# A change to a kernel

A Trainium2 kernel in Tile for eight cores. Each change is traced through the code before it is run; then its result is given, and at the end why.

## The inputs

From the reference program:

~~~python
D_MODEL = 2048
BATCH = 1
SEQ = 512
DEPTH = 1
CHUNK = 64
Q_BLOCK = 128
SB_HEADS = 8
SB_HEAD_DIM = 128
SB_WIDTH = SB_HEADS * SB_HEAD_DIM
SGU_GROUPS = 8
SGU_GROUP_DIM = 128
SGU_WIDTH = SGU_GROUPS * SGU_GROUP_DIM
SGU_LEN = 128
D_FF = 4 * D_MODEL
IN_COLS = 3 * SB_WIDTH + 2 * SGU_WIDTH + 2 * D_MODEL
EPS = 1e-6
kernel_name = "hybrid_stickbreak_sgu_block"
_drawn_inputs = setup_float32
def setup_float32(seed: int = 0) -> dict:
    key = jax.random.key(0)
    ks = jax.random.split(key, 16)
    f32 = jnp.float32
    nrm = lambda k, shape, s: jax.random.normal(k, shape, f32) * s
    return {
        "x": nrm(ks[0], (BATCH, SEQ, D_MODEL), 1.0),
        "g_mix": 1.0 + nrm(ks[1], (DEPTH, D_MODEL), 0.05),
        "w_in": nrm(ks[2], (DEPTH, D_MODEL, IN_COLS), D_MODEL ** -0.5),
        "g_q": 1.0 + nrm(ks[3], (DEPTH, SB_HEADS, SB_HEAD_DIM), 0.05),
        "g_k": 1.0 + nrm(ks[4], (DEPTH, SB_HEADS, SB_HEAD_DIM), 0.05),
        "sgu_ln_g": 1.0 + nrm(ks[5], (DEPTH, SGU_WIDTH), 0.05),
        "sgu_ln_b": nrm(ks[6], (DEPTH, SGU_WIDTH), 0.02),
        "w_spatial": nrm(ks[7], (DEPTH, SGU_GROUPS, SGU_LEN, SGU_LEN), SGU_LEN ** -0.5),
        "b_spatial": 1.0 + nrm(ks[8], (DEPTH, SGU_GROUPS, SGU_LEN), 0.05),
        "w_oa": nrm(ks[9], (DEPTH, SB_WIDTH, D_MODEL), SB_WIDTH ** -0.5),
        "w_ob": nrm(ks[10], (DEPTH, SGU_WIDTH, D_MODEL), SGU_WIDTH ** -0.5),
        "w_out": nrm(ks[11], (DEPTH, D_MODEL, D_MODEL), D_MODEL ** -0.5),
        "g_ff": 1.0 + nrm(ks[12], (DEPTH, D_MODEL), 0.05),
        "w_ff1": nrm(ks[13], (DEPTH, D_MODEL, D_FF), D_MODEL ** -0.5),
        "w_ff2": nrm(ks[14], (DEPTH, D_FF, D_MODEL), D_FF ** -0.5),
    }
def setup_float32(seed=0):
    import zlib
    import numpy as np
    out = dict(_drawn_inputs(seed))
    spreads = {}
    factors = {'g_q': 7.947, 'g_k': 7.617, 'sgu_ln_g': 3.799, 'sgu_ln_b': 8.0, 'b_spatial': 3.626}
    for name, (base, spread) in spreads.items():
        noise = np.random.default_rng([zlib.crc32(name.encode()), seed]).standard_normal(out[name].shape)
        drawn = base * np.exp(spread * noise) if base else spread * noise
        out[name] = __import__('jax').numpy.asarray(drawn.astype(out[name].dtype))
    for name, factor in factors.items():
        out[name] = (out[name] * factor).astype(out[name].dtype)
    return out
def setup_inputs():
    return {k: jnp.asarray(v).astype(jnp.bfloat16) for k, v in setup_float32(0).items()}
~~~

## The kernel

This version passes the check below.

~~~python
import concourse.bass as bass
from concourse import mybir
BF = mybir.dt.bfloat16
F32 = mybir.dt.float32
ALU = mybir.AluOpType
ACT = mybir.ActivationFunctionType
CORES = ("core_a", "core_b", "hbm")
GROUPS = [list(range(8))]
EPS = 1e-6
NEG = -30000.0
def input_shard_spec():
    return {
        "g_q": (None, CORES, None),
        "g_k": (None, CORES, None),
        "sgu_ln_g": (None, CORES),
        "sgu_ln_b": (None, CORES),
        "w_spatial": (None, CORES, None, None),
        "b_spatial": (None, CORES, None),
        "w_oa": (None, None, CORES),
        "w_ob": (None, None, CORES),
        "w_out": (None, None, CORES),
        "g_ff": (None, CORES),
        "w_ff1": (None, None, CORES),
        "w_ff2": (None, None, CORES),
    }
def kernel(tc, ins, outs):
    nc = tc.nc
    PE, V, S, G, SP = nc.tensor, nc.vector, nc.scalar, nc.gpsimd, nc.sync
    out = outs[0]
    x = ins["x"]
    ET = mybir.EngineType
    DEP = mybir.DependencyInfo(mybir.DependencyClass.Sync, mybir.DependencyReason.DATA)
    with (
        tc.sbuf_pool(name="const", bufs=1) as cp,
        tc.sbuf_pool(name="acts", bufs=1) as ap_,
        tc.sbuf_pool(name="tmp", bufs=4) as tp,
        tc.psum_pool(name="mm", bufs=4) as mmp,
        tc.psum_pool(name="zz", bufs=2) as zzp,
        tc.psum_pool(name="sm", bufs=2) as smp,
        tc.manual_schedule(engines={ET.PE, ET.Activation, ET.DVE, ET.SP}),
    ):
        last = {}
        T = {}
        waiting = []
        def defer(n, fn):
            waiting.append([n, fn])
        def MM(*a, **k):
            last["pe"] = PE.matmul(*a, **k)
            for w in waiting:
                w[0] -= 1
            while waiting and waiting[0][0] <= 0:
                waiting.pop(0)[1]()
        def TR(*a):
            last["pe"] = PE.transpose(*a)
        def mm(dt=F32, shape=None):
            return mmp.tile(shape or [128, 512], dt, name="mm", tag="mm")
        def sm(shape, dt=F32):
            return smp.tile(shape, dt, name="sm", tag="sm")
        def A(i, shape, name):
            return ap_.tile(shape, BF, name=name, tag=f"A{i}")
        x_sb = [A(i, [128, 2, 2048], f"x_sb{i}") for i in range(2)]
        for tb in range(2):
            SP.dma_start(out=x_sb[tb // 2][:, tb % 2, :], in_=x[0, tb * 128:(tb + 1) * 128, :])
        pid = SP.partition_id()
        w_in = ins["w_in"]
        def load_win(tile, c0, col, n):
            for kh in range(2):
                SP.dma_start(
                    out=tile[:, kh * 8:(kh + 1) * 8, c0:c0 + n],
                    in_=w_in[0, kh * 1024:(kh + 1) * 1024, bass.ds(pid * n + col, n)].rearrange("(k p) c -> p k c", p=128),
                )
        stag = cp.tile([128, 128], BF, name="stag")
        stag2 = cp.tile([128, 128], BF, name="stag2")
        V.memset(stag[:], 0.0)
        S.dma_start(out=stag[0:16, :], in_=ins["g_mix"][0, :].rearrange("(k p) -> k p", p=128))
        S.preload_act_table_set("gelu_and_others")
        onesf = cp.tile([128, 128], F32, name="onesf")
        V.memset(onesf[:], 1.0)
        identf = cp.tile([128, 128], F32, name="identf")
        G.affine_select(out=identf[:], in_=onesf[:], compare_op=ALU.is_equal, fill=0.0, base=0, pattern=[[-1, 128]], channel_multiplier=1)
        ident = cp.tile([128, 128], BF, name="ident")
        V.tensor_copy(ident[:], identf[:])
        mhalf = cp.tile([128, 4], F32, name="mhalf")
        V.memset(mhalf[:], -0.5)
        V.memset(stag2[:], 0.0)
        w_ga = A(4, [128, 16, 256], "w_ga")
        w_vv = A(5, [128, 16, 256], "w_vv")
        w_qk = A(6, [128, 16, 256], "w_qk")
        w_gb = A(7, [128, 16, 256], "w_gb")
        w_u = ap_.tile([128, 16, 128], BF, name="w_u", tag="G0")
        load_win(w_ga, 0, 5120, 256)
        for tb in range(2, 4):
            SP.dma_start(out=x_sb[tb // 2][:, tb % 2, :], in_=x[0, tb * 128:(tb + 1) * 128, :])
        load_win(w_qk, 0, 0, 128)
        load_win(w_qk, 128, 1024, 128)
        G.dma_start(out=stag2[0:1, :], in_=ins["g_q"][0, :, :])
        G.dma_start(out=stag2[1:2, :], in_=ins["g_k"][0, :, :])
        G.dma_start(out=stag2[2:3, :], in_=ins["sgu_ln_g"][:, :])
        G.dma_start(out=stag2[3:5, :], in_=ins["g_ff"][0, :].rearrange("(k p) -> k p", p=128))
        wsp = cp.tile([128, 128], BF, name="wsp")
        G.dma_start(out=wsp[:], in_=ins["w_spatial"][0, 0, :, :])
        rows = cp.tile([1, 2, 128], BF, name="rows")
        G.dma_start(out=rows[:, 0, :], in_=ins["sgu_ln_b"][:, :])
        G.dma_start(out=rows[:, 1, :], in_=ins["b_spatial"][0, :, :])
        load_win(w_vv, 0, 2048, 128)
        load_win(w_vv, 128, 4096, 128)
        load_win(w_u, 0, 3072, 128)
        load_win(w_gb, 0, 7168, 256)
        xo = ap_.tile([128, 4, 256], BF, name="xo")
        SP.dma_start(out=xo[:], in_=x[0, :, bass.ds(pid * 256, 256)].rearrange("(t p) c -> p t c", p=128))
        w_ab = ap_.tile([128, 2, 8, 256], BF, name="w_ab", tag="w_ab")
        w_ob, w_oa = w_ab[:, 0], w_ab[:, 1]
        w1 = [ap_.tile([128, 16, 256], BF, name=f"w1_{i}") for i in range(4)]
        w2 = [ap_.tile([128, 8, 2, 256], BF, name="w2_0")]
        queue = []
        def later(dst, src):
            queue.append((dst, src))
        def halves(tile, src, n):
            r = src.rearrange("(k p) c -> p k c", p=128)
            for kh in range(2):
                later(tile[:, kh * n:(kh + 1) * n, :], r[:, kh * n:(kh + 1) * n, :])
        later(w_ob, ins["w_ob"][0].rearrange("(k p) c -> p k c", p=128))
        later(w_oa, ins["w_oa"][0].rearrange("(k p) c -> p k c", p=128))
        def later_wo():
            T["w_o"] = ap_.tile([128, 16, 256], BF, name="w_o", tag="w_o")
            halves(T["w_o"], ins["w_out"][0], 8)
        for i in range(4):
            halves(w1[i], ins["w_ff1"][0, :, i * 256:(i + 1) * 256], 8)
        def later_w2(i):
            for j in range(2):
                later(w2[i][:, :, j, :], ins["w_ff2"][0].rearrange("(r f j p) c -> p f j r c", r=8, f=4, j=2, p=128)[:, i, j])
        later_w2(0)
        def pace(n=1):
            for _ in range(n):
                if queue:
                    dst, src = queue.pop(0)
                    d = SP.dma_start(out=dst, in_=src)
                    tc.add_manual_dep(d.ins, last["pe"].ins.name, DEP, reason="pace the weight loads")
        pc = cp.tile([128, 16], F32, name="pc")
        pc2 = cp.tile([128, 8], F32, name="pc2")
        gq = cp.tile([128, 1], F32, name="gq")
        trif = cp.tile([128, 128], F32, name="trif")
        tri = cp.tile([128, 128], BF, name="tri")
        mneg = cp.tile([128, 256], BF, name="mneg")
        nones = cp.tile([128, 128], BF, name="nones")
        epsc = cp.tile([128, 1], F32, name="epsc")
        nident = cp.tile([128, 128], BF, name="nident")
        onesm = cp.tile([128, 128], BF, name="onesm")
        ones1 = cp.tile([128, 1], BF, name="ones1")
        gk, lng, gff = pc2[:, 1:2], pc2[:, 2:3], pc2[:, 3:5]
        G.affine_select(out=trif[:], in_=onesf[:], compare_op=ALU.is_ge, fill=0.0, base=0, pattern=[[-1, 128]], channel_multiplier=1)
        def first_consts():
            ps = sm([128, 128], BF)
            TR(ps[:], stag[:], ident[:])
            V.tensor_copy(pc[:], ps[:, 0:16])
        def more_consts():
            V.tensor_scalar(tri[:], trif[:], -1.0, None, ALU.mult)
            V.memset(mneg[:, 128:256], 0.0)
            V.tensor_scalar(mneg[:, 0:128], trif[:], NEG, None, ALU.mult)
            V.memset(nones[:], -1.0)
            V.tensor_scalar(nident[:], identf[:], -1.0, None, ALU.mult)
            V.memset(epsc[:], EPS)
            V.memset(onesm[:], 1.0 / 128.0)
            V.memset(ones1[:], 1.0)
        xT = [A(2 + h, [128, 16, 256], f"xT{h}") for h in range(2)]
        ssq = cp.tile([128, 4], F32, name="ssq")
        r = cp.tile([128, 4], F32, name="r")
        rT = cp.tile([128, 512], F32, name="rT")
        def prep(tb):
            t = slice((tb % 2) * 128, (tb % 2) * 128 + 128)
            xs = x_sb[tb // 2][:, tb % 2, :]
            for kq in range(2):
                pt = mm(BF, [128, 8, 128])
                for k in range(8):
                    kk = kq * 8 + k
                    TR(pt[:, k, :], xs[:, kk * 128:(kk + 1) * 128], ident[:])
                nv = 3 if kq else 8
                V.tensor_tensor(
                    xT[tb // 2][:, kq * 8:kq * 8 + nv, t], pt[:, 0:nv],
                    pc[:, kq * 8:kq * 8 + nv].unsqueeze(2).to_broadcast([128, nv, 128]), ALU.mult)
                for k in range(nv, 8):
                    kk = kq * 8 + k
                    S.mul(xT[tb // 2][:, kk, t], pt[:, k, :], pc[:, kk:kk + 1])
        junk = ap_.tile([128, 2, 2048], BF, name="junk", tag="w_o")
        def squares(tb, eng):
            xs = x_sb[tb // 2][:, tb % 2, :]
            if eng is S:
                S.activation(junk[:, 0], xs, ACT.Square, accum_out=ssq[:, tb:tb + 1])
            else:
                V.scalar_tensor_tensor(junk[:, 1], xs, 1.0, xs, ALU.mult, ALU.mult, accum_out=ssq[:, tb:tb + 1])
        def stat(h):
            t = slice(2 * h, 2 * h + 2)
            V.tensor_scalar(r[:, t], ssq[:, t], 1.0 / 2048.0, EPS, ALU.mult, ALU.add)
            G.tensor_tensor(r[:, t], r[:, t], mhalf[:, 0:2], ALU.pow)
        rd = [cp.tile([128, 2, 128], F32, name=f"rd{h}") for h in range(2)]
        def rdiag(h):
            for b in range(2):
                V.tensor_scalar(rd[h][:, b], identf[:], r[:, 2 * h + b:2 * h + b + 1], None, ALU.mult)
        def rbc(h):
            ps = sm([128, 256])
            MM(ps[:], onesf[:], rd[h][:].rearrange("p a b -> p (a b)"), start=True, stop=True)
            V.tensor_copy(rT[:, hs(h)], ps[:])
        def hs(h):
            return slice(h * 256, h * 256 + 256)
        def rTb(h):
            return rT[:, hs(h)].unsqueeze(1).to_broadcast([128, 2, 256])
        def proj(ps, w, h, m):
            for k in range(16):
                MM(ps, w[:, k, m * 128:(m + 1) * 128], xT[h][:, k, :], start=(k == 0), stop=(k == 15))
        tga = ap_.tile([128, 2, 2, 256], F32, name="tga")
        tgb = ap_.tile([128, 2, 2, 256], F32, name="tgb")
        def gate_evac(ps, tg, h):
            V.tensor_tensor(tg[:, h], ps[:], rTb(h), ALU.mult)
        def gate_tanh(tg, h):
            S.activation(tg[:, h], tg[:, h], ACT.Tanh, scale=0.5)
        v_sb = ap_.tile([128, 4, 128], BF, name="v_sb")
        vg = ap_.tile([128, 4, 128], F32, name="vg")
        st = cp.tile([128, 4, 2], F32, name="st")
        def vv(tb):
            ps = mm(F32, [128, 256])
            for k in range(16):
                MM(ps[:], xT[tb // 2][:, k, (tb % 2) * 128:(tb % 2) * 128 + 128], w_vv[:, k, :], start=(k == 0), stop=(k == 15))
            S.mul(vg[:, tb, :], ps[:, 128:256], r[:, tb:tb + 1])
            V.tensor_scalar(v_sb[:, tb, :], ps[:, 0:128], r[:, tb:tb + 1], None, ALU.mult)
        def vgelu():
            for tb in range(4):
                S.activation(vg[:, tb, :], vg[:, tb, :], ACT.Gelu, accum_out=st[:, tb, 0:1])
                jk = tp.tile([128, 128], F32, name="jk", tag="jk", bufs=2)
                V.scalar_tensor_tensor(jk[:], vg[:, tb, :], 1.0, vg[:, tb, :], ALU.mult, ALU.mult, accum_out=st[:, tb, 1:2])
        st_all = cp.tile([128, 8, 8], F32, name="st_all")
        st4 = cp.tile([128, 4, 8], F32, name="st4")
        mom = cp.tile([128, 4, 2], F32, name="mom")
        rstd = cp.tile([128, 4], F32, name="rstd")
        vn = ap_.tile([128, 4, 128], BF, name="vn")
        cur = {}
        def open_group(outs_, n):
            cur["cm"] = tc.collective(replica_groups=GROUPS, shared_outs=outs_, sems=n)
            cur["cc"] = cur["cm"].__enter__()
            cur["i"] = 0
        def close_group():
            cur["cm"].__exit__(None, None, None)
        def allgather(dst, src):
            cc, i = cur["cc"], cur["i"]
            cur["i"] += 1
            cc.remote_dma_broadcast_einops(dst, src, remote_sem=cc.sems[i], repeat="R p f -> S p R f")
            cc.wait_inc(cc.sems[i], 16, acquire=[dst])
        def ln_exchange():
            allgather(st_all[:], st[:].rearrange("p a b -> p (a b)"))
        def ln_stats():
            V.tensor_tensor(st4[:], st_all[:, 0:4, :], st_all[:, 4:8, :], ALU.add)
            V.tensor_tensor(st4[:, 0:2, :], st4[:, 0:2, :], st4[:, 2:4, :], ALU.add)
            V.tensor_tensor(mom[:].rearrange("p a b -> p (a b)"), st4[:, 0, :], st4[:, 1, :], ALU.add)
            V.tensor_scalar(mom[:], mom[:], 1.0 / 1024.0, None, ALU.mult)
            V.tensor_tensor(rstd[:], mom[:, :, 0], mom[:, :, 0], ALU.mult)
            V.tensor_tensor(rstd[:], mom[:, :, 1], rstd[:], ALU.subtract)
            V.tensor_scalar(rstd[:], rstd[:], 0.0, EPS, ALU.max, ALU.add)
            G.tensor_tensor(rstd[:], rstd[:], mhalf[:], ALU.pow)
        def ln_apply():
            for tb in range(4):
                V.tensor_scalar(vn[:, tb, :], vg[:, tb, :], mom[:, tb, 0:1], rstd[:, tb:tb + 1], ALU.subtract, ALU.mult)
        wT = cp.tile([128, 128], BF, name="wT")
        bias2 = cp.tile([128, 128], F32, name="bias2")
        def spatial_consts():
            ps = sm([128, 128], BF)
            TR(ps[:], stag2[:], ident[:])
            V.tensor_copy(pc2[:], ps[:, 0:8])
            V.tensor_scalar(gq[:], pc2[:, 0:1], 128.0 ** -0.5, None, ALU.mult)
            ps = sm([128, 128], BF)
            TR(ps[:], wsp[:], ident[:])
            V.tensor_copy(wT[:], ps[:])
            V.memset(wT[64:128, 0:64], 0.0)
        rowsf = cp.tile([1, 3, 128], F32, name="rowsf")
        def spatial_consts2():
            V.tensor_copy(rowsf[:, 0:2, :], rows[:])
            ps = sm([1, 128])
            MM(ps[:], ones1[:], wT[:], start=True, stop=True)
            V.tensor_copy(rowsf[:, 2, :], ps[:])
        def spatial_consts3():
            ps = sm([128, 128])
            MM(ps[:], rowsf[:, 0, :], rowsf[:, 2, :], start=True, stop=False)
            MM(ps[:], onesf[0:1, :], rowsf[:, 1, :], start=False, stop=True)
            V.tensor_copy(bias2[:], ps[:])
        qn = ap_.tile([128, 512], BF, name="qn")
        kn = ap_.tile([128, 512], BF, name="kn")
        qs = [None, None]
        sq = [None, None]
        def qk_evac(h, ps):
            qs[h] = tp.tile([128, 2, 256], F32, name="qs", tag="f2")
            V.tensor_tensor(qs[h][:], ps[:], rTb(h), ALU.mult)
            sq[h] = tp.tile([128, 512], BF, name="sq", tag="b1")
            S.activation(sq[h][:], qs[h][:].rearrange("p a b -> p (a b)"), ACT.Square)
        def qk_norm(h):
            ms = sm([128, 512])
            MM(ms[:], onesm[:], sq[h][:], start=True, stop=True)
            fac = tp.tile([128, 2, 256], F32, name="fac", tag="f2")
            facf = fac[:].rearrange("p a b -> p (a b)")
            S.activation(facf, ms[:], ACT.Ln, bias=epsc[:, 0:1])
            S.activation(facf, facf, ACT.Exp, scale=-0.5)
            V.scalar_tensor_tensor(qn[:, hs(h)], qs[h][:, 0, :], gq[:, 0:1], fac[:, 0, :], ALU.mult, ALU.mult)
            V.scalar_tensor_tensor(kn[:, hs(h)], qs[h][:, 1, :], gk, fac[:, 1, :], ALU.mult, ALU.mult)
        ug = ap_.tile([128, 512], F32, name="ug")
        def uproj(h):
            ps = mm(F32, [128, 256])
            proj(ps[:], w_u, h, 0)
            V.tensor_tensor(ug[:, hs(h)], ps[:], rT[:, hs(h)], ALU.mult)
        def ugelu():
            S.activation(ug[:], ug[:], ACT.Gelu)
        o_snd = ap_.tile([128, 2, 256], BF, name="o_snd")
        s_snd = ap_.tile([128, 512], BF, name="s_snd")
        def sgu():
            ps = sm([128, 4, 128])
            for b in range(4):
                MM(ps[:, b, :], vn[:, b, :], wT[:], start=True, stop=True)
            t1 = tp.tile([128, 4, 128], F32, name="t1", tag="f2")
            V.scalar_tensor_tensor(t1[:], ps[:], lng, bias2[:].unsqueeze(1).to_broadcast([128, 4, 128]), ALU.mult, ALU.add)
            for h in range(2):
                V.tensor_tensor(s_snd[:, hs(h)], t1[:, 2 * h:2 * h + 2].rearrange("p a b -> p (a b)"), ug[:, hs(h)], ALU.mult)
            for h in range(2):
                allgather(T["s_all"][:, h], s_snd[:, hs(h)])
        class Att:
            def __init__(self, h):
                self.h, self.nb = h, 2 * h + 2
                self.width = [512] * h + [384]
                self.hi, self.lo, self.at, self.z = [], [], [], []
                self.cols = []
                for sb in range(self.nb):
                    t0 = 128 if sb == self.nb - 1 else 0
                    self.cols.append((sb // 2, (sb % 2) * 256, 256 - t0, t0))
            def scores(self, p):
                h = self.h
                if h == 0:
                    zt = mm()
                else:
                    zt = zzp.tile([128, 512], F32, name="zz", tag="zz")
                self.z.append(zt)
                for sb in (2 * p, 2 * p + 1):
                    _, c0, n, t0 = self.cols[sb]
                    first = sb % 2 == 0
                    if sb >= 2 * h:
                        MM(zt[:, c0:c0 + n], ident[:], mneg[:, 0:n], start=first, stop=False, skip_group_check=True)
                        first = False
                    MM(zt[:, c0:c0 + n], kn[:, sb * 128:(sb + 1) * 128], qn[:, h * 256 + t0:h * 256 + 256], start=first, stop=True, skip_group_check=True)
            def soft(self):
                n = self.h + 1
                ms = []
                for p in range(n):
                    w, z = self.width[p], self.z[p]
                    m = tp.tile([128, 512], F32, name="att_m", tag="f2")
                    V.tensor_scalar(m[:, 0:w], z[:, 0:w], 30.0, None, ALU.min)
                    S.activation(m[:, 0:w], m[:, 0:w], ACT.Exp)
                    S.activation(m[:, 0:w], m[:, 0:w], ACT.Ln, bias=1.0)
                    ms.append(m)
                for p in range(n):
                    w, z, m = self.width[p], self.z[p], ms[p]
                    sp = tp.tile([128, 512], F32, name="att_sp", tag="f2")
                    V.tensor_tensor(sp[:, 0:w], m[:, 0:w], z[:, 0:w], ALU.max)
                    a = tp.tile([128, 512], BF, name="att_hi", tag="b1")
                    b = tp.tile([128, 512], BF, name="att_lo", tag="b1")
                    V.tensor_copy(a[:, 0:w], sp[:, 0:w])
                    V.tensor_tensor(b[:, 0:w], sp[:, 0:w], a[:, 0:w], ALU.subtract)
                    self.hi.append(a)
                    self.lo.append(b)
            def tails(self):
                nb, cols = self.nb, self.cols
                for sb in range(nb - 1, -1, -1):
                    p, c0, n, t0 = cols[sb]
                    zt = self.z[p]
                    MM(zt[:, c0:c0 + n], tri[:], self.hi[p][:, c0:c0 + n], start=False, stop=False, skip_group_check=True)
                    for s2 in range(sb + 1, nb):
                        p2, c2, n2, t2 = cols[s2]
                        d = t2 - t0
                        MM(zt[:, c0 + d:c0 + d + n2], nones[:], self.hi[p2][:, c2:c2 + n2], start=False, stop=False, skip_group_check=True)
                    MM(zt[:, c0:c0 + n], nident[:], self.lo[p][:, c0:c0 + n], start=False, stop=True, skip_group_check=True)
                    if sb % 2 == 0:
                        w = self.width[p]
                        a = tp.tile([128, 512], BF, name="att_a", tag="b1")
                        S.activation(a[:, 0:w], zt[:, 0:w], ACT.Exp)
                        self.at.insert(0, a)
            def values(self):
                h = self.h
                po = sm([128, 256])
                for sb, (p, c0, n, t0) in enumerate(self.cols):
                    MM(po[:, t0:256], v_sb[:, sb, :], self.at[p][:, c0:c0 + n], start=(sb == 0), stop=(sb == self.nb - 1))
                V.tensor_copy(o_snd[:, h, :], po[:])
                allgather(T["o_all"][:, h], o_snd[:, h, :])
        m_snd = ap_.tile([128, 2, 2, 256], BF, name="m_snd")
        m_all = [None, None]
        tas = [None, None]
        def merge_a(h):
            pa = mm(F32, [128, 2, 256])
            for m in range(2):
                for k in range(8):
                    MM(pa[:, m, :], w_oa[:, k, m * 128:(m + 1) * 128], T["o_all"][:, h, k, :], start=(k == 0), stop=(k == 7))
            tas[h] = tp.tile([128, 2, 256], F32, name="ma", tag="ta", bufs=2)
            V.scalar_tensor_tensor(tas[h][:], tga[:, h], 1.0, pa[:], ALU.add, ALU.mult)
        def merge_b(h):
            for m in range(2):
                pb = mm(F32, [128, 256])
                for k in range(8):
                    MM(pb[:], w_ob[:, k, m * 128:(m + 1) * 128], T["s_all"][:, h, k, :], start=(k == 0), stop=(k == 7))
                tb_ = tp.tile([128, 256], F32, name="mb", tag="f1", bufs=2)
                V.scalar_tensor_tensor(tb_[:], tgb[:, h, m, :], 1.0, pb[:], ALU.add, ALU.mult)
                V.tensor_tensor(m_snd[:, h, m, :], tb_[:], tas[h][:, m, :], ALU.add)
                allgather(m_all[h][:, m], m_snd[:, h, m, :])
        xn = ap_.tile([128, 4, 256], BF, name="xn")
        g_snd = ap_.tile([128, 4, 2, 128], BF, name="g_snd")
        g_all = [None, None]
        sx = cp.tile([128, 4], F32, name="sx")
        sx_all = cp.tile([128, 8, 4], F32, name="sx_all")
        rr2 = cp.tile([128, 4], F32, name="rr2")
        def wout(h):
            def send(b):
                tb = 2 * h + b
                pt = sm([128, 2, 128], BF)
                for m in range(2):
                    TR(pt[:, m, :], xn[:, tb, m * 128:(m + 1) * 128], ident[:])
                V.tensor_tensor(g_snd[:, tb], pt[:], gff.unsqueeze(2).to_broadcast([128, 2, 128]), ALU.mult)
                allgather(g_all[h][:, b], g_snd[:, tb].rearrange("p a b -> p (a b)"))
                if tb == 3:
                    allgather(sx_all[:], sx[:])
                    close_group()
            for b in range(2):
                tb = 2 * h + b
                ps = mm(F32, [128, 256])
                n = 0
                for m in range(2):
                    for rk in range(8):
                        MM(ps[:], m_all[h][:, m, rk, b * 128:(b + 1) * 128], T["w_o"][:, rk * 2 + m, :], start=(n == 0), stop=(n == 15))
                        n += 1
                V.scalar_tensor_tensor(xn[:, tb, :], ps[:], 0.5, xo[:, tb, :], ALU.mult, ALU.add)
                jk = tp.tile([128, 256], BF, name="jk2", tag="jk", bufs=2)
                S.activation(jk[:], xn[:, tb, :], ACT.Square, accum_out=sx[:, tb:tb + 1])
                defer(8, lambda b=b: send(b))
        def ff_scale():
            V.tensor_reduce(rr2[:], sx_all[:].rearrange("p r t -> p t r"), mybir.AxisListType.X, ALU.add)
            V.tensor_scalar(rr2[:], rr2[:], 1.0 / 2048.0, EPS, ALU.mult, ALU.add)
            V.reciprocal(rr2[:], rr2[:])
        act_tag = [[2, 3, 4, 5], [6, 7, 0, 1]]
        act_all = [None, None]
        def ff1(h):
            for fp in range(4):
                ps = mm(F32, [128, 2, 2, 128])
                for j in range(2):
                    for k in range(16):
                        MM(ps[:, j], w1[fp][:, k, j * 128:(j + 1) * 128],
                           g_all[h][:, :, k // 2, (k % 2) * 128:(k % 2) * 128 + 128], start=(k == 0), stop=(k == 15))
                if h == 0 and fp == 0:
                    for hh in range(2):
                        act_all[hh] = [A(act_tag[hh][f], [128, 8, 512], f"act{hh}{f}") for f in range(4)]
                    open_group([a[:] for hh in range(2) for a in act_all[hh]], 8)
                a = tp.tile([128, 512], BF, name="ft", tag="ft", bufs=3)
                pf = ps[:].rearrange("p a b c -> p (a b c)")
                rl = tp.tile([128, 512], F32, name="rl", tag="f2")
                S.activation(rl[:], pf, ACT.Relu)
                V.tensor_tensor(a[:], rl[:], pf, ALU.mult)
                allgather(act_all[h][fp][:], a[:])
                yield fp
        y_snd = ap_.tile([128, 4, 256], BF, name="y_snd")
        def ff2(tb):
            h, b = tb // 2, tb % 2
            if tb == 0:
                for hh in range(2):
                    full[hh] = ap_.tile([128, 2, 2048], BF, name=f"full{hh}", tag=("G0", "o_all")[hh])
                open_group([f[:] for f in full], 6)
            f = full[h][:, b, :].rearrange("p (r c) -> p r c", r=8)
            o = out[0, tb * 128:(tb + 1) * 128, :].rearrange("p (r c) -> p r c", r=8)
            for c0, c1 in (((0, 256),) if tb < 3 else ((0, 128), (128, 256))):
                ps = mm(F32, [128, c1 - c0])
                n = 0
                for fp in range(4):
                    for rk in range(8):
                        for j in range(2):
                            MM(ps[:], act_all[h][fp][:, rk, j * 256 + b * 128:j * 256 + b * 128 + 128], w2[fp][:, rk, j, c0:c1], start=(n == 0), stop=(n == 63))
                            n += 1
                V.scalar_tensor_tensor(y_snd[:, tb, c0:c1], ps[:], rr2[:, tb:tb + 1], xn[:, tb, c0:c1], ALU.mult, ALU.add)
                for p0, p1 in (((0, 128),) if c0 == 0 else ((0, 64), (64, 128))):
                    allgather(f[p0:p1, :, c0:c1], y_snd[p0:p1, tb, c0:c1])
                    SP.dma_start(out=o[p0:p1, :, c0:c1], in_=f[p0:p1, :, c0:c1])
        full = [None, None]
        T["o_all"] = ap_.tile([128, 2, 8, 256], BF, name="o_all", tag="o_all")
        T["s_all"] = ap_.tile([128, 2, 8, 256], BF, name="s_all", tag="s_all")
        first_consts()
        squares(0, S)
        prep(0)
        prep(1)
        squares(1, V)
        ps0 = mm(F32, [128, 2, 256])
        def ga0(kh, m):
            for k in range(8 * kh, 8 * kh + 8):
                MM(ps0[:, m, :], w_ga[:, k, m * 128:(m + 1) * 128], xT[0][:, k, :], start=(k == 0 and m == 0), stop=(k == 15), skip_group_check=True)
        ga0(0, 0)
        ga0(0, 1)
        prep(2)
        stat(0)
        ga0(1, 0)
        prep(3)
        rdiag(0)
        squares(2, S)
        ga0(1, 1)
        ps1 = mm(F32, [128, 2, 256])
        def evac0():
            rbc(0)
            gate_evac(ps0, tga, 0)
            gate_tanh(tga, 0)
            squares(3, V)
            stat(1)
            rdiag(1)
            more_consts()
        defer(20, evac0)
        proj(ps1[:, 0, :], w_ga, 1, 0)
        proj(ps1[:, 1, :], w_ga, 1, 1)
        ps = mm(F32, [128, 2, 256])
        proj(ps[:, 0, :], w_qk, 0, 0)
        rbc(1)
        gate_evac(ps1, tga, 1)
        gate_tanh(tga, 1)
        S.preload_act_table_set("natural_log_exp_and_others")
        for h in range(2):
            m_all[h] = A(h, [128, 2, 8, 256], f"m_all{h}")
        open_group([T["o_all"][:], T["s_all"][:], st_all[:], m_all[0][:], m_all[1][:]], 9)
        spatial_consts()
        proj(ps[:, 1, :], w_qk, 0, 1)
        qk_evac(0, ps)
        ps = mm(F32, [128, 2, 256])
        defer(12, lambda: qk_norm(0))
        proj(ps[:, 0, :], w_qk, 1, 0)
        spatial_consts2()
        later_wo()
        proj(ps[:, 1, :], w_qk, 1, 1)
        pace(2)
        qk_evac(1, ps)
        att = [Att(0), Att(1)]
        att[0].scores(0)
        att[0].soft()
        defer(12, lambda: qk_norm(1))
        vv(0)
        pace(2)
        spatial_consts3()
        vv(1)
        pace(2)
        att[0].tails()
        att[1].scores(0)
        att[1].scores(1)
        att[1].soft()
        vv(2)
        pace(2)
        att[0].values()
        vv(3)
        pace(2)
        defer(8, att[1].tails)
        uproj(0)
        pace(2)
        S.preload_act_table_set("gelu_and_others")
        vgelu()
        ln_exchange()
        uproj(1)
        ugelu()
        att[1].values()
        ps = mm(F32, [128, 2, 256])
        proj(ps[:, 0, :], w_gb, 0, 0)
        ln_stats()
        proj(ps[:, 1, :], w_gb, 0, 1)
        pace()
        gate_evac(ps, tgb, 0)
        gate_tanh(tgb, 0)
        ln_apply()
        ps = mm(F32, [128, 2, 256])
        proj(ps[:, 0, :], w_gb, 1, 0)
        pace()
        sgu()
        proj(ps[:, 1, :], w_gb, 1, 1)
        gate_evac(ps, tgb, 1)
        gate_tanh(tgb, 1)
        merge_a(0)
        merge_a(1)
        for h in range(2):
            g_all[h] = ap_.tile([128, 2, 8, 256], BF, name=f"g_all{h}", tag=("G0", "o_all")[h])
        merge_b(0)
        merge_b(1)
        close_group()
        open_group([g_all[0][:], g_all[1][:], sx_all[:]], 5)
        wout(0)
        wout(1)
        w2.append(ap_.tile([128, 8, 2, 256], BF, name="w2_1", tag="w_ab"))
        w2.append(ap_.tile([128, 8, 2, 256], BF, name="w2_2", tag="s_all"))
        w2.append(ap_.tile([128, 8, 2, 256], BF, name="w2_3", tag="w_o"))
        for i in range(1, 4):
            later_w2(i)
        for h in range(2):
            for fp in ff1(h):
                if h == 0:
                    pace(2)
        close_group()
        assert not queue, len(queue)
        ff_scale()
        for tb in range(4):
            ff2(tb)
        close_group()
~~~

## The check

Each version is built for the chip and then run in the instruction-level simulator with its race detector on. The run must end, and the outputs must be finite and agree with the reference within bounds. A version can fail by a data race, a semaphore race, a deadlock, NaN or inf, wrong values, a read of memory that it has not written, or a refusal by the build. The simulator fills memory that was never written with NaN and refuses most reads of bytes that still belong to an earlier tile. Tile gives a tile its slot at its first write; tiles of one tag take their slots in the order in which the code first writes them, while other ready work may be reordered; a deadlock over slots is found when the kernel is built. The race detector takes semaphore waits and drains, with what follows from them, as order. Queue order serves between TensorE's matmuls and transposes, except in the row-tile case below; on another engine it does not order a compute instruction's write after an earlier compute instruction's read, whatever the distance. It also counts as data races, when nothing orders them, two engines on one PSUM bank and 32-partition quadrant, reads included; two matmuls from different row tiles of one tiling mode into one bank and quadrant; and two Pool instructions in which different Q7 cores both read or both write the same 16 partitions, the cores being counted from each operand's start partition. A wait on an engine's compute instruction covers its earlier compute instructions. Most reads of SBUF or PSUM bytes last written under another tensor's name are refused, padding included.

## Change 1, to the kernel above

~~~diff
--- before.py
+++ after.py
@@ -129,7 +129,6 @@
         def later_w2(i):
             for j in range(2):
                 later(w2[i][:, :, j, :], ins["w_ff2"][0].rearrange("(r f j p) c -> p f j r c", r=8, f=4, j=2, p=128)[:, i, j])
-        later_w2(0)
         def pace(n=1):
             for _ in range(n):
                 if queue:
@@ -494,7 +493,9 @@
         stat(0)
         ga0(1, 0)
         prep(3)
+        squares(3, V)
         rdiag(0)
+        stat(1)
         squares(2, S)
         ga0(1, 1)
         ps1 = mm(F32, [128, 2, 256])
@@ -502,8 +503,6 @@
             rbc(0)
             gate_evac(ps0, tga, 0)
             gate_tanh(tga, 0)
-            squares(3, V)
-            stat(1)
             rdiag(1)
             more_consts()
         defer(20, evac0)
@@ -549,7 +548,6 @@
         pace(2)
         defer(8, att[1].tails)
         uproj(0)
-        pace(2)
         S.preload_act_table_set("gelu_and_others")
         vgelu()
         ln_exchange()
@@ -560,14 +558,13 @@
         proj(ps[:, 0, :], w_gb, 0, 0)
         ln_stats()
         proj(ps[:, 1, :], w_gb, 0, 1)
-        pace()
+        pace(2)
         gate_evac(ps, tgb, 0)
         gate_tanh(tgb, 0)
         ln_apply()
         ps = mm(F32, [128, 2, 256])
+        defer(4, sgu)
         proj(ps[:, 0, :], w_gb, 1, 0)
-        pace()
-        sgu()
         proj(ps[:, 1, :], w_gb, 1, 1)
         gate_evac(ps, tgb, 1)
         gate_tanh(tgb, 1)
@@ -584,7 +581,7 @@
         w2.append(ap_.tile([128, 8, 2, 256], BF, name="w2_1", tag="w_ab"))
         w2.append(ap_.tile([128, 8, 2, 256], BF, name="w2_2", tag="s_all"))
         w2.append(ap_.tile([128, 8, 2, 256], BF, name="w2_3", tag="w_o"))
-        for i in range(1, 4):
+        for i in range(4):
             later_w2(i)
         for h in range(2):
             for fp in ff1(h):
~~~

### Trace

1. The diff, hunk by hunk.
   - Hunk 1 drops the early `later_w2(0)`: two entries leave the load queue (`w2[0]`).
   - Hunk 2 puts `squares(3, V)` after `prep(3)`, and `stat(1)` after `rdiag(0)` and before `squares(2, S)`. It touches `ssq`, `r` and `junk`.
   - Hunk 3 removes those two calls from `evac0`.
   - Hunk 4 removes the `pace(2)` after `uproj(0)`.
   - Hunk 5 turns one `pace()` into `pace(2)`, removes another, and replaces the direct `sgu()` with `defer(4, sgu)` before the third gate projection.
   - Hunk 6 runs `later_w2` over `range(4)`.

2. Queue counts, hunks 1, 4, 5 and 6. Entries before `ff1`: `w_ob`, `w_oa` (2), `w1` (4 x 2 = 8), `w_o` (2), making 12. Paces: `pace(2)` after the last q/k projection and after each of `vv(0)` to `vv(3)`, 10 in all, then the new `pace(2)`, 12. The queue is empty at `merge_a`, and `w_o` is the last pair issued, before `wout`. Then `later_w2` adds 4 x 2 = 8, and `ff1(0)` yields four times with `pace(2)`, 8. `assert not queue` holds. In the earlier code the totals were 14 and 14, then 6 entries against 8 possible pops, also consistent.

3. Does any consumer now precede its load? `w2[0]` is read first in `ff2(0)`, after all of `ff1`; its two loads go out at the first yield. `w1[3]` is loaded within the first 10 pops. `w_o` shares a tag with `junk`, whose last writer comes long before. Every load is written ahead of its reader, so Tile makes the data wait.

4. `defer(4, sgu)`. The earlier `defer(8, att[1].tails)` fires inside the 16 matmuls of `uproj(0)`, so the list is empty when `sgu` joins. On the fourth MM of `proj(ps[:, 0, :], w_gb, 1, 0)` the entry is popped and then called; the four MMs inside see an empty list, so nothing recurses. They write a tile from `sm`, another bank than `ps`, so their `start=True` clears no bit of the open gate group. `vn`, `lng`, `bias2` and `ug` are written earlier. The two allgathers keep their order after `o_all`'s; the sems are 1 + 2 + 2 + 4 = 9, as declared.

5. `squares(3, V)` moved. It reads `x_sb[1][:, 1, :]`, loaded by the second loop and already used by `prep(3)`. It writes `junk[:, 1]` and `ssq[:, 3:4]`. The earlier write of `junk[:, 1]` is by `squares(1, V)` on the same engine, a dependency Tile tracks. Nothing wrong here.

6. `stat(1)` moved: who has written what it reads? With h = 1, `t = slice(2, 4)`, and the first line is `V.tensor_scalar(r[:, t], ssq[:, t], 1.0 / 2048.0, EPS, ALU.mult, ALU.add)`. Column 3 comes from `squares(3, V)`, two calls earlier. Column 2 is written only by `S.activation(junk[:, 0], xs, ACT.Square, accum_out=ssq[:, tb:tb + 1])` with tb = 2, and that call now stands after `stat(1)`. Column 0 came from `squares(0, S)` and column 1 from `squares(1, V)`; neither covers column 2, and no memset of `ssq` exists.

7. Could scheduling put the write first? Dependencies follow traced order: the read is recorded first, so the later Scalar write becomes a write after read and waits for it. Activation and DVE are also under `manual_schedule`. The deferral does not help, since `stat(1)` is no longer inside `evac0`. Column 2 of `ssq`, a tile whose slot exists since `squares(0, S)`, is therefore read unwritten on every schedule.

8. What follows: `r[:, 2]` takes the NaN fill and the Pool `pow` keeps it. `stat(1)` is never called again. `rdiag(1)` then spreads it over `rd[1][:, 0]`, `rbc(1)` over `rT`, and `vv(2)` reads `r[:, 2:3]`. Had the read been let through, the NaN would reach the outputs.

9. Weighing. The queue changes and the deferred `sgu` close. The certain fault is the read of `ssq[:, 2:3]` before its only writer, met early, before any exchange. The forecast is a read of never-written memory; NaN in later values is its consequence and the nearest alternative label.

Verdict before the run: it reads memory that it has not written, or goes out of bounds (chance of passing: 2 in 100).

### Result

The version read memory that it had not written, or went out of bounds.

~~~text
concourse.bass_interp.WorkerFailure: Worker process crashed during simulation: 1 (exit code 1), 2 (exit code 1), 3 (exit code 1), 4 (exit code 1), 5 (exit code 1), 6 (exit code 1), 7 (exit code 1), 8 (exit code 1)
Worker 1 raised RuntimeError: Attempt to read data for sbuf tensor ssq_186 (id: 41) accessed memory that's partially uninitialized
(The other workers' errors are in this exception's `raised`, and on stderr.)
~~~

## Trying a fix

Step 6 found it: the message's tile `ssq_186` is `ssq`, partially uninitialized because column 2 is missing when `stat(1)` reads columns 2 and 3. The repair must put `squares(2, S)` ahead of `stat(1)`; swapping those two lines keeps the early statistics the change wanted.

~~~diff
--- before.py
+++ after.py
@@ -496,6 +496,6 @@
         squares(3, V)
         rdiag(0)
+        squares(2, S)
         stat(1)
-        squares(2, S)
         ga0(1, 1)
         ps1 = mm(F32, [128, 2, 256])
~~~

With the swap, columns 2 and 3 of `ssq` both have writers before `stat(1)`, and Tile makes the Vector read wait for the Scalar accumulation. That Scalar work needs nothing that Vector writes later, so no cycle arises. `rdiag(1)` still follows in `evac0`. The residual risk lies in parts the failed run may not have reached: the deferred `sgu` and the load queue, with 12 entries for 12 pops and then 8 for 8. Chance of passing: 93 in 100.

The patched version passed the check.

The run confirms that the swap cures the read; the patched version was not run on a chip. Only the wait that the data needs is added: `stat(1)` now holds the Vector queue until `squares(2, S)` is done, one place later than the change put it. The move out of `evac0`, the queue changes and the deferred `sgu` remain; the run passed them together, so none is proven alone.

## Why change 1 failed

Tile records dependencies in traced order: a read waits for writers traced before it, not for one traced later, and a writer traced later waits for the read. The message names only the tile and says that it is partly unwritten; that the missing part is column 2 follows from the order of the code. In the original kernel `defer(20, evac0)` put `stat(1)` off to a point after `squares(2, S)`.

A chip would be harmed (not run): `r[:, 2]` would come from whatever those bytes held, and the third block of 128 tokens would carry that factor.

The trace in hindsight. The forecast was right. Step 6 decided it by listing the writer of each `ssq` column, and step 7 settled that traced order makes the Scalar write follow the read. The queue count in step 2 recounts: 2 + 8 + 2 = 12 entries against 10 + 2 pops, then 8 against 8. In step 4 the semaphores recount to 1 + 2 + 2 + 4 = 9. The patched version keeps the queue changes and `defer(4, sgu)` and passes, which agrees with steps 2 to 5. The NaN spread in step 8 was not run, since the simulator stopped at the read.

To carry over. When a read is moved earlier, or a write that it needs is moved later, list each part of the slice that is read and find the call, traced before the read, that writes it; a writer of a neighbouring part does not cover the rest.
